# A change to a kernel

A Trainium2 kernel in Tile. Each change is traced through the code before it is run; then its result is given, and at the end why.

## The inputs

From the reference program:

~~~python
D_MODEL = 1024
BATCH = 1
SEQ = 1024
DEPTH = 1
DEC_BATCH = 1
DEC_SEQ = 32
PAST_LEN = 1024
CHUNK = 64
Q_BLOCK = 128
H_A = 8
D_NOPE = 64
D_ROPE = 32
D_VA = 64
D_CQ = 256
D_CKV = 256
ROPE_BASE = 10000.0
H_B = 4
D_HB = 64
W_B = H_B * 2 * D_HB
D_MIX = H_A * D_VA + W_B
D_IN = D_CQ + D_CKV + D_ROPE + 3 * W_B
D_FF = 2816
CONV_W = 3
D_PLE = 256
ALPHA = (2 * DEPTH) ** 0.25
BETA = (8 * DEPTH) ** -0.25
EPS = 1e-5
kernel_name = "hymba_mla_diffattn_convglu_stream_step"
_first_inputs = setup_inputs
_narrow_inputs = setup_inputs
~~~

The reference program's inputs, by name, type and shape:

~~~text
x_prompt: float32 [1, 1024, 1024]
x_sample: float32 [1, 32, 1024]
cache_ckv: float32 [1, 1, 1024, 256]
cache_krope: float32 [1, 1, 1024, 32]
cache_diff_k: float32 [1, 1, 1024, 4, 2, 64]
cache_diff_v: float32 [1, 1, 1024, 4, 128]
state_ffn_conv: float32 [1, 1, 2, 5632]
p_prompt: float32 [1, 1, 1024, 256]
p_sample: float32 [1, 1, 32, 256]
w_in: float32 [1, 1024, 2080]
g_cq: float32 [1, 256]
w_uq: float32 [1, 256, 768]
g_ckv: float32 [1, 256]
w_uk: float32 [1, 256, 512]
w_uv: float32 [1, 256, 512]
lambda_q1: float32 [1, 64]
lambda_k1: float32 [1, 64]
lambda_q2: float32 [1, 64]
lambda_k2: float32 [1, 64]
g_subln: float32 [1, 128]
w_o: float32 [1, 1024, 1024]
ln1_g: float32 [1, 1024]
ln1_b: float32 [1, 1024]
w_up: float32 [1, 1024, 5632]
conv_w: float32 [1, 3, 5632]
conv_b: float32 [1, 5632]
w_down: float32 [1, 2816, 1024]
ln2_g: float32 [1, 1024]
ln2_b: float32 [1, 1024]
w_ple_gate: float32 [1, 1024, 1024]
b_ple_gate: float32 [1, 1024]
w_ple_proj: float32 [1, 256, 1024]
~~~

## The kernel

This version passes the check below. Parts that the changes do not touch are left out, as marked.

~~~python
import math
from contextlib import ExitStack
import concourse.bass as bass
import concourse.tile as tile
from concourse import mybir
from concourse._compat import with_exitstack
F32 = mybir.dt.float32
F32R = mybir.dt.float32r
AF = mybir.ActivationFunctionType
ALU = mybir.AluOpType
AX = mybir.AxisListType
D = 1024
SEQ = 1024
DEC = 32
H_A = 8
H_B = 4
D_FF = 2816
NF = D_FF // 128
ALPHA = 2.0 ** 0.25
EPS = 1e-5
LAM_INIT = 0.8 - 0.6 * math.exp(-0.3 * 0)
SCALE_A = 96.0 ** -0.5
SCALE_B = 64.0 ** -0.5
BIG = 3.0e38
T = 1058
S0 = 1026
NB = ((0, 354), (354, 352), (706, 352))
TOK = [(t * 128, 128) for t in range(8)] + [(S0, DEC)]
@with_exitstack
def layer(ctx: ExitStack, tc: tile.TileContext, a, o):
    nc = tc.nc
    PE, ACT, DVE, POOL, SP = nc.tensor, nc.scalar, nc.vector, nc.gpsimd, nc.sync
    cpool = ctx.enter_context(tc.tile_pool(name="cpool", bufs=1))
    G = ctx.enter_context(tc.tile_pool(name="G", bufs=8))
    WP = ctx.enter_context(tc.tile_pool(name="WP", bufs=6))
    SL = ctx.enter_context(tc.tile_pool(name="SL", bufs=4))
    ST = ctx.enter_context(tc.tile_pool(name="ST", bufs=2))
    SM = ctx.enter_context(tc.tile_pool(name="SM", bufs=4))
    PM = ctx.enter_context(tc.tile_pool(name="PM", bufs=4, space=bass.MemoryType.PSUM))
    PD = ctx.enter_context(tc.tile_pool(name="PD", bufs=2, space=bass.MemoryType.PSUM))
    uid = [0]
    def nm(s):
        uid[0] += 1
        return f"{s}{uid[0]}"
    def gtile(shape, dt=F32R):
        return G.tile(shape, dt, tag="g", name=nm("g"))
    def pair(shape=(128, 2, T), dt=F32R):
        return WP.tile(list(shape), dt, tag="w", name=nm("w"))
    def slab(shape=(128, T), dt=F32):
        return SL.tile(list(shape), dt, tag="s", name=nm("s"))
    def stg(shape=(128, T)):
        return ST.tile(list(shape), F32, tag="t", name=nm("t"))
    def pm(shape=(128, 512)):
        return PM.tile(list(shape), F32, tag="m", name=nm("pm"))
    def pd(shape=(128, 1024)):
        return PD.tile(list(shape), F32, tag="d", name=nm("pd"))
    def small(n, dt=F32, tag=None, bufs=None):
        return SM.tile([128, n], dt, tag=tag or f"sm{n}", name=nm("sm"), bufs=bufs)
    def f(ap):
        return ap.bitcast(F32)
    def sub(eng, out, x, y):
        eng.tensor_tensor(out, x, y, ALU.subtract)
    def split(hi, lo, src, eng=None):
        ACT.copy(hi, src)
        sub(eng or DVE, lo, src, f(hi))
    gate = [None]
    def held(ins):
        if gate[0] is not None:
            tc.add_manual_dep(
                ins.ins,
                gate[0].ins.name,
                mybir.DependencyInfo(mybir.DependencyClass.NoSync, mybir.DependencyReason.DATA),
                reason="not ahead of its phase",
            )
        return ins
    def load(dst, src):
        return held(SP.dma_start(dst, src))
    def zero(ap):
        return held(POOL.memset(ap, 0.0))
    def scale(eng, out, x, s):
        return eng.tensor_scalar(out, x, s, 0.0, ALU.mult, ALU.add)
    def wload(srcs, n, eng=None):
        st = stg()
        for off, width, src in srcs:
            v = st[:, off : off + width]
            if len(src.shape) == 3:
                v = v.rearrange("p (a b) -> p a b", a=src.shape[1])
            load(v, src)
        w = pair()
        split(w[:, 0, :n], w[:, 1, :n], st[:, :n], eng)
        return w
    def three(ps, pairs):
        last = len(pairs) - 1
        for i, (sh, sl, mh, ml) in enumerate(pairs):
            PE.matmul(ps, sh, mh, start=(i == 0), stop=False)
            PE.matmul(ps, sh, ml, start=False, stop=False)
            PE.matmul(ps, sl, mh, start=False, stop=(i == last))
    def sample_rows(ps, st, wk, K, N):
        for k in range(K):
            hi, lo = wk(k)
            PE.matmul(ps[: 2 * DEC, :N], st(k), hi, start=(k == 0), stop=False)
            PE.matmul(ps[: 2 * DEC, :N], st(k), lo, start=False, stop=(k == K - 1))
    def compact(tiles, nk):
        d = small(512, F32R, tag="sam", bufs=1)[:, : nk * 64].rearrange("p (k h c) -> p k h c", k=nk, h=2)
        for i, g in enumerate(tiles):
            kk = min(2, nk - 2 * i)
            ACT.copy(d[:, 2 * i : 2 * i + kk], f(g[:, :kk, :, S0:T]))
        return d.rearrange("p k h c -> p k (h c)")
    def srow():
        return small(512, tag="srow", bufs=2)
    ident = cpool.tile([128, 128], F32, name="ident")
    SP.dma_start(ident, a["c_id"])
    neghalf = cpool.tile([128, 1], F32, name="neghalf")
    POOL.memset(neghalf, -0.5)
    def rstd(out, var, n, scale):
        v = small(n)
        w = v[: out.shape[0], :n]
        DVE.tensor_scalar(w, var, scale, EPS, ALU.mult, ALU.add)
        POOL.tensor_tensor(out, w, neghalf[: out.shape[0], 0:1].to_broadcast([out.shape[0], n]), ALU.pow)
    w_in = a["w_in"].rearrange("(k p) c -> p k c", p=128)
    xT = [gtile([128, 2, 2, T]) for _ in range(4)]
    for g in xT:
        POOL.memset(f(g[:, :, :, 1024:S0]), 0.0)
    def x_in(t):
        c0, n = TOK[t]
        st = stg()
        load(st[:n, :D], a["x_p"][c0 : c0 + n, :] if t < 8 else a["x_s"][:, :])
        for q in range(2):
            ps = pm((128, 4, 128))
            for j in range(4):
                k = 4 * q + j
                PE.transpose(ps[:, j, :n], st[:n, k * 128 : (k + 1) * 128], ident[:n, :n])
            for i in range(2):
                d = xT[2 * q + i]
                split(d[:, :, 0, c0 : c0 + n], d[:, :, 1, c0 : c0 + n], ps[:, 2 * i : 2 * i + 2, :n])
    def xs(k, hl, c0, n):
        return xT[k // 2][:, k % 2, hl, c0 : c0 + n]
    def feat_w(c):
        return wload([(0, 1024, w_in[:, :, c : c + 128])], 1024)
    def feat_block(w, dst, b):
        wv = w[:, :, :1024].rearrange("p h (k c) -> p h k c", k=8)
        c0, n = NB[b]
        ps = pm()
        three(ps[:, :n], [(wv[:, 0, k], wv[:, 1, k], xs(k, 0, c0, n), xs(k, 1, c0, n)) for k in range(8)])
        ACT.copy(dst[:, c0 : c0 + n], ps[:, :n])
    dk = gtile([128, 4, T], F32)
    dq = gtile([128, 4, T], F32)
    for t in (0, 1, 2):
        x_in(t)
# ... lines 150 to 174 left out
    def tok_tile(t, wk, N, out):
        c0, n = TOK[t]
        ps = pm()
        if t < 8:
            three(ps[:, :N], [(xs(k, 0, c0, n), xs(k, 1, c0, n), *wk(k)) for k in range(8)])
            out(ps[:, :N])
        else:
            sample_rows(ps, lambda k: xsam[:, k], wk, 8, N)
            s = srow()
            ACT.copy(s[:DEC, :N], ps[DEC : 2 * DEC, :N])
            DVE.tensor_tensor(s[:DEC, :N], ps[:DEC, :N], s[:DEC, :N], ALU.add)
            out(s[:DEC, :N])
    rows_s = cpool.tile([DEC, 1024], F32, name="rows_s", tag="x4")
# ... lines 188 to 199 left out
        def out_c(ps):
            n = ps.shape[0]
            junk = srow()
            ss = small(2)
            ACT.activation(junk[:n, :256], ps[:, :256], AF.Square, accum_out=ss[:n, 0:1])
            rstd(ss[:n, 1:2], ss[:n, 0:1], 1, 1.0 / 256.0)
            d = (cc[:, t] if t < 8 else cc_s)[:, which * 256 : (which + 1) * 256]
            DVE.scalar_tensor_tensor(d, ps[:, :256], ss[:n, 1:2], gbc[:n, which], ALU.mult, ALU.mult)
            if which:
                ACT.copy(kraw[:n, t], ps[:, 256:288])
                SP.dma_start(o["ckv_p"][t * 128 : (t + 1) * 128, :] if t < 8 else o["ckv_s"], d)
# ... lines 211 to 216 left out
    kr = cpool.tile([128, 9, 32], F32, name="kr")
# ... lines 218 to 229 left out
    lam = cpool.tile([128, 1], F32, name="lam")
# ... lines 231 to 234 left out
    ls = cpool.tile([128, 4], F32, name="ls")
# ... lines 236 to 241 left out
    g8 = cpool.tile([128, 128], F32, name="g8")
    load(g8, a["g_subln"].to_broadcast([128, 128]))
    scale(POOL, g8, g8, 1.0 - LAM_INIT)
    def dk_rows(t):
        c0, n = TOK[t]
        ps = pm((128, 4, 128))
        for h in range(4):
            PE.transpose(ps[:n, h], dk[:, h, c0 : c0 + n], ident)
        s = srow()
        ACT.copy(s[:n], ps[:n].rearrange("p h c -> p (h c)"))
        SP.dma_start(o["dk_p"][c0 : c0 + n, :] if t < 8 else o["dk_s"], s[:n])
    mixB = dq
    col = cpool.tile([128, 4], F32, name="col")
    load(col, a["c_col"])
    coef = cpool.tile([128, 1], F32, name="coef")
    DVE.tensor_scalar(coef, lam, col[:, 3:4], col[:, 2:3], ALU.mult, ALU.add)
    V = {}
    def sb_init():
        V["ds"] = slab()
        load(V["ds"][:, :1056], a["c_ds"])
        V["qbd"] = qbd = slab((128, 4, 2, 128), F32R)
        POOL.memset(f(qbd), 0.0)
        for h in range(4):
            for m in range(2):
                r = m * 64
                c = (h % 2) * 64 + m * 32
                split(qbd[r : r + 64, h, 0, c : c + 32], qbd[r : r + 64, h, 1, c : c + 32], dq[r : r + 64, h, S0:T])
        V["ptc"] = slab((128, 8, 128))
        V["ptl"] = cpool.tile([DEC, 128], F32, name="ptl", tag="ptl")
    def sb_keys(g, q):
        if q == 0:
            V["dkT"] = [pair() for _ in range(2)]
            for i in range(2):
                split(V["dkT"][i][:, 0, 1024:1056], V["dkT"][i][:, 1, 1024:1056], dk[:, 2 * g + i, S0:T])
        st = stg()
        load(st[:, :1024].rearrange("p (k c) -> p k c", k=4),
             a["cache_dk"].rearrange("(k p) c -> p k c", p=128)[:, 4 * q : 4 * q + 4, g * 256 : (g + 1) * 256])
        for i in range(2):
            ps = pm()
            for j in range(4):
                PE.transpose(ps[:, j * 128 : (j + 1) * 128], st[:, j * 256 + i * 128 : j * 256 + (i + 1) * 128], ident)
            cs = slice(512 * q, 512 * q + 512)
            split(V["dkT"][i][:, 0, cs], V["dkT"][i][:, 1, cs], ps)
    def sb_scores(g):
        sb = slab()
        st = small(8, tag="bst", bufs=4)
        qbd, dkT = V["qbd"], V["dkT"]
        for b in range(3):
            c = slice(352 * b, 352 * b + 352)
            ps = pm()
            three(ps[:, :352], [(qbd[:, 2 * g + i, 0], qbd[:, 2 * g + i, 1], dkT[i][:, 0, c], dkT[i][:, 1, c]) for i in range(2)])
            DVE.scalar_tensor_tensor(sb[:, c], V["ds"][:, c], col[:, g : g + 1], ps[:, :352], ALU.mult, ALU.add)
        DVE.reduce_max(st[:, 0:1], sb[:, :1056], AX.X)
        DVE.tensor_scalar(st[:, 1:2], st[:, 0:1], -SCALE_B, None, ALU.mult)
        ACT.activation(sb[:, :1056], sb[:, :1056], AF.Exp, bias=st[:, 1:2], scale=SCALE_B, accum_out=st[:, 2:3])
        DVE.reciprocal(st[:, 3:4], st[:, 2:3])
        DVE.tensor_tensor(st[:, 4:5], st[:, 3:4], coef, ALU.mult)
        scale(POOL, sb[:, :1056], sb[:, :1056], st[:, 4:5])
        V["sb"] = sb
    def sb_turn(g):
        sb = V["sb"]
        for k in range(9):
            n = 128 if k < 8 else DEC
            pt = pm()
            PE.transpose(pt[:n, :128], sb[:, k * 128 : k * 128 + n], ident)
            v = pt[:n, :128].rearrange("p (h m q) -> p h m q", h=2, m=2)
            d = V["ptc"][:, k, g * 64 : (g + 1) * 64] if k < 8 else V["ptl"][:, g * 64 : (g + 1) * 64]
            d = d.rearrange("p (h q) -> p h q", h=2)
            ACT.copy(d, v[:, :, 0])
            DVE.tensor_tensor(d, v[:, :, 1], d, ALU.add)
    def sb_values(k0):
        if k0 == 0:
            V["po"] = pd()
        st = stg()
        load(st[:, :1024].rearrange("p (k c) -> p k c", k=2),
             a["cache_dv"].rearrange("(k p) c -> p k c", p=128)[:, k0 : k0 + 2])
        for j in range(2):
            PE.matmul(V["po"][:, :512], V["ptc"][:, k0 + j], st[:, j * 512 : (j + 1) * 512], start=(k0 + j == 0), stop=False)
    def sb_end():
        po = V["po"]
        PE.matmul(po[:, :512], V["ptl"], dv_s, start=False, stop=True)
        ob = srow()[:, :128]
        for h in range(4):
            ACT.copy(ob[h * 32 : (h + 1) * 32], po[h * 32 : (h + 1) * 32, h * 128 : (h + 1) * 128])
        junk = srow()[:, :128]
        ss = small(2)
        ACT.activation(junk, ob, AF.Square, accum_out=ss[:, 0:1])
        rstd(ss[:, 1:2], ss[:, 0:1], 1, 1.0 / 128.0)
        DVE.scalar_tensor_tensor(ob, ob, ss[:, 1:2], g8, ALU.mult, ALU.mult)
        pt = pm()
        PE.transpose(pt[:, :128], ob, ident)
        ACT.copy(mixB[:, :, S0:T], pt[:, :128].rearrange("p (h q) -> p h q", h=4))
    steps = [sb_init]
    for g in range(2):
        steps += [lambda g=g: sb_keys(g, 0), lambda g=g: sb_keys(g, 1), lambda g=g: sb_scores(g)]
        steps += [lambda t=t: dk_rows(t) for t in (range(0, 4) if g == 0 else range(4, 9))]
        steps += [lambda g=g: sb_turn(g)]
    steps += [lambda k=k: sb_values(k) for k in range(0, 8, 2)]
    dv = gtile([128, 8, 512], F32)
    for blk in range(2):
        wd = [wload([(0, 1024, w_in[:, 4 * i : 4 * i + 4, 1568 + 256 * blk : 1824 + 256 * blk])], 1024) for i in range(2)]
        for t in (8, 0, 1, 2, 3, 4, 5, 6, 7):
            def out_dv(ps, t=t):
                d = dv[:, t] if t < 8 else dv_s
                ACT.copy(d[:, 256 * blk : 256 * blk + 256], ps)
                if blk:
                    SP.dma_start(o["dv_p"][t * 128 : (t + 1) * 128, :] if t < 8 else o["dv_s"], d)
            tok_tile(t, lambda k: tuple(wd[k // 4][:, hl, (k % 4) * 256 : (k % 4 + 1) * 256] for hl in (0, 1)), 256, out_dv)
            if steps:
                steps.pop(0)()
            if blk and steps:
                steps.pop(0)()
    for s in steps:
        s()
    sb_end()
    def softmax_rows(ps, bias, n, sc, out, mx):
        DVE.tensor_tensor_reduce(out, ps, bias, -sc, BIG, ALU.add, ALU.min, mx)
    def chunks(n):
        r = [(c, min(512, n - c)) for c in range(0, n, 512)]
        return [(c, max(w, 256)) for c, w in r]
    hooks = {}
    def hook(n, *fs):
        hooks.setdefault(n, []).extend(fs)
    bm, kq = {}, {}
    def prep_b(h):
        def bias():
            bm[h] = slab()
            if h == 0:
                load(bm[0][:, :1024], a["c_dist"])
            scale(POOL, bm[h][:, :1024], bm[max(h - 1, 0)][:, :1024], 0.25 if h else -2.0)
        def keys(m):
            r, q = m * 64, 64 - m * 64
            t4 = gtile([128, 4, T])
            K, Qh, Ql = t4[:, 0], t4[:, 1], t4[:, 2]
            ACT.copy(K[r : r + 64, :1024], dk[r : r + 64, h, :1024])
            scale(POOL, Qh[r : r + 64, :1024], dq[r : r + 64, h, :1024], 1.0)
            kq[h, m] = (K, Qh, Ql, t4)
        def low(m, c):
            r, q = m * 64, 64 - m * 64
            K, Qh, Ql, t4 = kq[h, m]
            cs = slice(c, c + 512)
            sub(DVE if h == 0 else POOL, Ql[r : r + 64, cs], dq[r : r + 64, h, cs], f(Qh[r : r + 64, cs]))
            sub(DVE if h == 0 else POOL, K[q : q + 64, cs], dk[r : r + 64, h, cs], f(K[r : r + 64, cs]))
            if c:
                SP.dma_start(f(t4[q : q + 64, 1:3, :1024]), f(t4[r : r + 64, 1:3, :1024]))
        return [lambda: (bias(), keys(0)), lambda: low(0, 0), lambda: low(0, 512), lambda: keys(1), lambda: low(1, 0), lambda: low(1, 512)]
    class UnitB:
        group = {}
        def __init__(self, h, i):
            self.h, self.i = h, i
        def front(self):
            h, i = self.h, self.i
            n = 128 * (i + 1)
            if i % 4 == 3:
                UnitB.group[h, i // 4] = small(16, tag="bss", bufs=3)
            ss = UnitB.group[h, i // 4]
            self.p = p2 = pair((128, 2, T), F32)
            st = small(8, tag="bst", bufs=4)
            for m in range(2):
                K, Qh, Ql, _ = kq[h, m]
                ps = pd()
                for c, w in chunks(n):
                    PE.matmul(ps[:, c : c + w], Qh[:, i * 128 : (i + 1) * 128], K[:, c : c + w], start=True, stop=False)
                    PE.matmul(ps[:, c : c + w], Ql[:, i * 128 : (i + 1) * 128], K[:, c : c + w], start=False, stop=True)
                softmax_rows(ps[:, :n], bm[h][:, 896 - 128 * i : 1024], n, SCALE_B, p2[:, m, :n], st[:, m : m + 1])
                acc = ss[:, i % 4 : i % 4 + 1] if m == 0 else st[:, 2:3]
                ACT.activation(p2[:, m, :n], p2[:, m, :n], AF.Exp, bias=st[:, m : m + 1], scale=-1.0, accum_out=acc)
            DVE.reciprocal(st[:, 3:4], st[:, 2:3])
            DVE.tensor_scalar(st[:, 4:5], ss[:, i % 4 : i % 4 + 1], st[:, 3:4], lam[:, 0:1], ALU.mult, ALU.mult)
            DVE.scalar_tensor_tensor(p2[:, 0, :n], p2[:, 1, :n], st[:, 4:5], p2[:, 0, :n], ALU.mult, ALU.add)
        def back(self):
            h, i, p2 = self.h, self.i, self.p
            ss = UnitB.group[h, i // 4]
            if i % 4 == 3:
                UnitB.po = pm((128, 4, 128))
            po = UnitB.po
            pT = slab((128, 8, 128))
            for k0 in range(0, i + 1, 4):
                kn = min(4, i + 1 - k0)
                pt = pm((128, 4, 128))
                for j in range(kn):
                    PE.transpose(pt[:, j], p2[:, 0, (k0 + j) * 128 : (k0 + j + 1) * 128], ident)
                ACT.copy(pT[:, k0 : k0 + kn], pt[:, :kn])
            ii = i % 4
            for k in range(i + 1):
                PE.matmul(po[:, ii], pT[:, k], dv[:, k, h * 128 : (h + 1) * 128], start=(k == 0), stop=(k == i))
            junk = srow()[:, :128]
            ACT.activation(junk, po[:, ii], AF.Square, accum_out=ss[:, 4 + ii : 5 + ii])
            if ii:
                return
            DVE.scalar_tensor_tensor(ss[:, 8:12], ss[:, 0:4], EPS, ss[:, 0:4], ALU.mult, ALU.mult)
            DVE.scalar_tensor_tensor(ss[:, 8:12], ss[:, 4:8], 1.0 / 128.0, ss[:, 8:12], ALU.mult, ALU.add)
            POOL.tensor_tensor(ss[:, 12:16], ss[:, 8:12], neghalf[:, 0:1].to_broadcast([128, 4]), ALU.pow)
            ob = small(512, tag="sam", bufs=1)
            for q in range(4):
                DVE.scalar_tensor_tensor(ob[:, q * 128 : (q + 1) * 128], po[:, q], ss[:, 12 + q : 13 + q], g8, ALU.mult, ALU.mult)
            hook(UnitB.step + 3, lambda: self.finish(ob))
        def finish(self, ob):
            h, half = self.h, self.i // 4
            pt = pm((128, 4, 128))
            for q in range(4):
                PE.transpose(pt[:, q], ob[:, q * 128 : (q + 1) * 128], ident)
            UnitB.last = ACT.copy(mixB[:, h, half * 512 : (half + 1) * 512], pt.rearrange("p a b -> p (a b)"))
    w_uq = a["w_uq"].rearrange("(k p) (h c) -> p k h c", p=128, c=96)
    w_uk = a["w_uk"].rearrange("(k p) c -> p k c", p=128)
    w_uv = a["w_uv"].rearrange("(k p) c -> p k c", p=128)
    SWAP = [(i + 16) % 32 for i in range(32)]
    L = {"vt": {}, "qrp": {}}
    def latent_in(t):
        if t == 0:
            L["cq"], L["ck"] = gtile([128, 2, 2, T]), gtile([128, 2, 2, T])
        c0, n = TOK[t]
        src = cc[:, t] if t < 8 else cc_s
        ps = pm((128, 4, 128))
        for j in range(4):
            PE.transpose(ps[:, j, :n], src[:, j * 128 : (j + 1) * 128], ident[:n, :n])
        for i, d in enumerate((L["cq"], L["ck"])):
            split(d[:, :, 0, c0 : c0 + n], d[:, :, 1, c0 : c0 + n], ps[:, 2 * i : 2 * i + 2, :n])
        if t == 8:
            for d in (L["cq"], L["ck"]):
                ACT.copy(d[:, :, :, 1024:S0], f(d[:, :, :, S0 : S0 + 2]))
    def weights_a(hf):
        h0 = 4 * hf
        L["wq"] = wload(
            [(256 * k, 256, w_uq[:, k, h0 : h0 + 4, 0:64]) for k in range(2)]
            + [(512 + 128 * k, 128, w_uq[:, k, h0 : h0 + 4, 64:96]) for k in range(2)],
            768,
        )
        L["wkv"] = wload(
            [(0, 512, w_uk[:, :, h0 * 64 : h0 * 64 + 256]), (512, 512, w_uv[:, :, h0 * 64 : h0 * 64 + 256])],
            1024,
        )
    def values(hf, t):
        if t == 0:
            L["vt"][hf] = gtile([128, 8, 4, 128])
        vt, wkv, ck = L["vt"][hf], L["wkv"], L["ck"]
        ps = pm()
        three(ps[:, :256], [(ck[:, k, 0, t * 128 : (t + 1) * 128], ck[:, k, 1, t * 128 : (t + 1) * 128],
                             wkv[:, 0, 512 + 256 * k : 768 + 256 * k], wkv[:, 1, 512 + 256 * k : 768 + 256 * k]) for k in range(2)])
        v = ps[:, :256].rearrange("p (h two c) -> p h two c", h=2, two=2)
        d = vt[:, t].rearrange("p (h two) c -> p h two c", two=2)
        for e in range(2):
            split(d[:, :, e, 64 * e : 64 * e + 64], d[:, :, e, 64 - 64 * e : 128 - 64 * e], v[:, :, e])
    def keys_init():
        L["QK"] = QK = [gtile([128, 2, 2, T]) for _ in range(2)]
        L["krs"] = krs = cpool.tile([128, DEC], F32R, name="krs")
        kps = pd()
        for t in range(8):
            PE.transpose(kps[:32, t * 128 : (t + 1) * 128], kr[:, t], ident)
        for e in range(2):
            split(QK[e][64:96, 1, 0, :1024], QK[e][64:96, 1, 1, :1024], kps[:32, :1024])
        kps = pm()
        PE.transpose(kps[:32, :DEC], kr[:DEC, 8], ident[:DEC, :DEC])
        ACT.copy(krs[0:32], kps[:32, :DEC])
        ACT.copy(krs[32:64], kps[:32, :DEC])
        sub(DVE, krs[64:96], kps[:32, :DEC], f(krs[0:32]))
        L["mixA"] = gtile([128, 4, T], F32)
        L["mask"] = slab()
        load(L["mask"][:, :1024], a["c_mask"])
        L["qsn"] = cpool.tile([128, 4, 64], F32, name="qs_nope", tag="y1")
        POOL.memset(L["qsn"], 0.0)
        L["qsr"] = cpool.tile([128, 2, 128], F32R, name="qs_rope", tag="y2")
    def rotary(hf):
        wq, cq = L["wq"], L["cq"]
        qrp = L["qrp"][hf] = pair()
        for c0, n in NB:
            tab = stg()
            load(tab[:, : 2 * n].rearrange("p (a c) -> p a c", a=2), a["c_rq"].rearrange("a p c -> p a c")[:, :, c0 : c0 + n])
            ps = pm()
            three(ps[:, :n], [(wq[:, 0, 512 + 128 * k : 640 + 128 * k], wq[:, 1, 512 + 128 * k : 640 + 128 * k],
                               cq[:, k, 0, c0 : c0 + n], cq[:, k, 1, c0 : c0 + n]) for k in range(2)])
            x, y = srow()[:, :n], srow()[:, :n]
            ACT.copy(y, ps[:, :n])
            DVE.tensor_tensor(x, ps[:, :n], tab[:, :n], ALU.mult)
            DVE.stream_shuffle(y, y, SWAP)
            POOL.tensor_tensor(y, y, tab[:, n : 2 * n], ALU.mult)
            DVE.tensor_tensor(x, x, y, ALU.add)
            split(qrp[:, 0, c0 : c0 + n], qrp[:, 1, c0 : c0 + n], x)
        for j in range(4):
            r = slice(32 * j, 32 * j + 32)
            for part, rows in ((0, 0), (1, 32), (0, 64)):
                ACT.copy(L["qsr"][rows : rows + 32, hf, 32 * j : 32 * j + 32], f(qrp[r, part, S0:T]))
    KB = ((0, 512), (512, 512))
    def prep_a(pr, park):
        hf, pp = pr // 2, pr % 2
        QK, qrp = L["QK"], L["qrp"][hf]
        if park:
            L["park"] = slab()
        j = 2 * pp
        SP.dma_start(f(QK[0][64:96, 0]), f(qrp[32 * j : 32 * j + 32]))
        if not park:
            SP.dma_start(f(QK[1][64:96, 0]), f(qrp[32 * j + 32 : 32 * j + 64]))
        for which in range(2):
            cT = L["ck"] if which else L["cq"]
            ww = L["wkv"] if which else L["wq"]
            for c0, n in KB if which else NB:
                ps = pm()
                three(ps[:, :n], [(ww[:, 0, 256 * k + 128 * pp : 256 * k + 128 * pp + 128],
                                   ww[:, 1, 256 * k + 128 * pp : 256 * k + 128 * pp + 128],
                                   cT[:, k, 0, c0 : c0 + n], cT[:, k, 1, c0 : c0 + n]) for k in range(2)])
                cs = slice(c0, c0 + n)
                split(QK[0][0:64, which, 0, cs], QK[0][0:64, which, 1, cs], ps[0:64, :n])
                if park:
                    ACT.copy(L["park"][64 * which : 64 * which + 64, cs], ps[64:128, :n])
                else:
                    split(QK[1][0:64, which, 0, cs], QK[1][0:64, which, 1, cs], ps[64:128, :n])
                if c0 + n == T:
                    for e in range(2):
                        r = slice(64 * e, 64 * e + 64)
                        ACT.copy(L["qsn"][r, pr, 32 * e : 32 * e + 32], ps[r, S0 - c0 : T - c0])
    def unpark(pr):
        hf, j = pr // 2, 2 * (pr % 2) + 1
        d, src = L["QK"][1], L["park"]
        SP.dma_start(f(d[64:96, 0]), f(L["qrp"][hf][32 * j : 32 * j + 32]))
        for which in range(2):
            s = src[64 * which : 64 * which + 64, :1024]
            h, l = d[0:64, which, 0, :1024], d[0:64, which, 1, :1024]
            scale(POOL, h, s, 1.0)
            if which:
                DVE.tensor_tensor(l, s, f(h), ALU.subtract)
            else:
                sub(POOL, l, s, f(h))
    class UnitA:
        pts = {}
        def __init__(self, h, i):
            self.h, self.i = h, i
        def front(self):
            h, i = self.h, self.i
            n = 128 * (i + 1)
            qk = L["QK"][h % 2]
            Q, K = qk[:96, 0], qk[:96, 1]
            self.p = p = slab() if i % 3 else stg()
            st = small(4, tag="ast", bufs=4)
            ps = pd()
            for c, w in chunks(n):
                three(ps[:, c : c + w], [(Q[:, 0, i * 128 : (i + 1) * 128], Q[:, 1, i * 128 : (i + 1) * 128],
                                          K[:, 0, c : c + w], K[:, 1, c : c + w])])
            softmax_rows(ps[:, :n], L["mask"][:, 896 - 128 * i : 1024], n, SCALE_A, p[:, :n], st[:, 0:1])
            ACT.activation(p[:, :n], p[:, :n], AF.Exp, bias=st[:, 0:1], scale=-1.0, accum_out=st[:, 1:2])
            DVE.reciprocal(st[:, 2:3], st[:, 1:2])
            UnitA.last = scale(POOL, p[:, :n], p[:, :n], st[:, 2:3])
        def back(self):
            h, i, p = self.h, self.i, self.p
            vt = L["vt"][h // 4]
            j, ib = divmod(i, 2)
            kt = 2 * (j + 1)
            if ib:
                UnitA.pts = [pair((128, 2, 4, 256)) for _ in range((kt + 3) // 4)]
            pts = UnitA.pts
            if i in (7, 3):
                UnitA.po = pm()
            po = UnitA.po
            for k0 in range(0, i + 1, 4):
                kn = min(4, i + 1 - k0)
                pt = pm((128, 4, 128))
                for jj in range(kn):
                    PE.transpose(pt[:, jj], p[:, (k0 + jj) * 128 : (k0 + jj + 1) * 128], ident)
                d = pts[k0 // 4]
                split(d[:, 0, :kn, 128 * ib : 128 * ib + 128], d[:, 1, :kn, 128 * ib : 128 * ib + 128], pt[:, :kn])
            if ib:
                POOL.memset(f(pts[-1][:, :, (kt - 1) % 4, 0:128]), 0.0)
                return
            c = 256 * (j % 2)
            for k in range(kt):
                for hl in range(2):
                    PE.matmul(po[:, c : c + 256], vt[:, k, h % 4], pts[k // 4][:, hl, k % 4],
                              start=(k == 0 and hl == 0), stop=(k == kt - 1 and hl == 1))
            if j % 2 == 0:
                e = h % 2
                own, oth = slice(64 * e, 64 * e + 64), slice(64 - 64 * e, 128 - 64 * e)
                d = L["mixA"][own, h // 2, 256 * j : 256 * j + 512]
                ACT.copy(d, po[oth])
                DVE.tensor_tensor(d, po[own], d, ALU.add)
    def sa_query():
        x = pair((128, 2, T), F32)
        L["wukT"] = wukT = x[:, 0, :1024].rearrange("p (a b) -> p a b", a=4)
        st = stg()
        load(st[:, :1024].rearrange("p (k c) -> p k c", k=2), w_uk)
        for k in range(2):
            ps = pm((128, 4, 128))
            for pr in range(4):
                PE.transpose(ps[:, pr], st[:, k * 512 + pr * 128 : k * 512 + pr * 128 + 128], ident)
            ACT.copy(wukT[:, :, k * 128 : (k + 1) * 128], ps)
        L["qab"] = qab = pair((128, 2, 2, 256))
        for k in range(2):
            ps = pm()
# ... lines 628 to 630 left out
    def sa_load():
        L["cth"] = gtile([128, 2, 2, T])
        g = gtile([128, 2, 2, T], F32)
        L["call"] = g[:, 0].rearrange("p a b -> p (a b)")[:, :2048].rearrange("p (k c) -> p k c", k=8)
        L["pta"] = g[:, 1].rearrange("p a b -> p (a b)")[:, :2048].rearrange("p (k c) -> p k c", k=8)
        load(L["call"], a["cache_ckv"].rearrange("(k p) c -> p k c", p=128))
    def sa_keys(k):
        cth, call = L["cth"], L["call"]
        for q in range(2):
            ps = pm()
            for j in range(4):
                PE.transpose(ps[:, j * 128 : (j + 1) * 128], call[:, 4 * q + j, k * 128 : (k + 1) * 128], ident)
            split(cth[:, k, 0, 512 * q : 512 * q + 512], cth[:, k, 1, 512 * q : 512 * q + 512], ps)
        ACT.copy(cth[:, k, :, 1024:1056], f(L["ck"][:, k, :, S0:T]))
    def sa_rotary():
        crs = stg()[:, :256].rearrange("p (k c) -> p k c", k=8)
        load(crs, a["cache_kr"].rearrange("(k p) c -> p k c", p=128))
        krc = L["krc"] = pair()[:, 0]
        kps = pd()
        for t in range(8):
            PE.transpose(kps[:32, t * 128 : (t + 1) * 128], crs[:, t], ident)
        ACT.copy(krc[0:32, :1024], kps[:32])
        ACT.copy(krc[32:64, :1024], kps[:32])
        sub(DVE, krc[64:96, :1024], kps[:32], f(krc[0:32, :1024]))
        ACT.copy(krc[:96, 1024:1056], f(L["krs"][:96]))
        L["ptal"] = cpool.tile([DEC, 256], F32, name="ptal", tag="ptl")
    def sa_scores(g):
        sb = L["sb", g] = slab()
        st = small(8, tag="bst", bufs=4)
        gs = slice(128 * g, 128 * g + 128)
        qab, cth, krc = L["qab"], L["cth"], L["krc"]
        for b in range(3):
            c = slice(352 * b, 352 * b + 352)
            ps = pm()
            PE.matmul(ps[:, :352], L["qsr"][:96, g], krc[:96, c], start=True, stop=False)
            for k in range(2):
                PE.matmul(ps[:, :352], qab[:, k, 0, gs], cth[:, k, 0, c], start=False, stop=False)
                PE.matmul(ps[:, :352], qab[:, k, 0, gs], cth[:, k, 1, c], start=False, stop=False)
                PE.matmul(ps[:, :352], qab[:, k, 1, gs], cth[:, k, 0, c], start=False, stop=(k == 1))
            ACT.copy(sb[:, c], ps[:, :352])
        DVE.reduce_max(st[:, 0:1], sb[:, :1056], AX.X)
        DVE.tensor_scalar(st[:, 1:2], st[:, 0:1], -SCALE_A, None, ALU.mult)
        ACT.activation(sb[:, :1056], sb[:, :1056], AF.Exp, bias=st[:, 1:2], scale=SCALE_A, accum_out=st[:, 2:3])
        DVE.reciprocal(st[:, 3:4], st[:, 2:3])
        scale(POOL, sb[:, :1056], sb[:, :1056], st[:, 3:4])
    def sa_turn(g):
        sb = L["sb", g]
        gs = slice(128 * g, 128 * g + 128)
        for k0 in range(0, 8, 4):
            pt = pm((128, 4, 128))
            for j in range(4):
                PE.transpose(pt[:, j], sb[:, (k0 + j) * 128 : (k0 + j + 1) * 128], ident)
            ACT.copy(L["pta"][:, k0 : k0 + 4, gs], pt)
        pt = pm()
        PE.transpose(pt[:DEC, :128], sb[:, 1024:1056], ident)
        ACT.copy(L["ptal"][:, gs], pt[:DEC, :128])
    def sa_values(k):
        if k == 0:
            L["ola"] = srow()
        ps = pm()
        for j in range(8):
            PE.matmul(ps[:, :256], L["call"][:, j, k * 128 : (k + 1) * 128], L["pta"][:, j], start=(j == 0), stop=False)
        PE.matmul(ps[:, :256], cc_s[:, 256 + k * 128 : 384 + k * 128], L["ptal"], start=False, stop=True)
        ACT.copy(L["ola"][:, k * 256 : (k + 1) * 256], ps[:, :256])
    def sa_end():
        wv = stg()
        load(wv[:, :1024].rearrange("p (k c) -> p k c", k=2), w_uv)
        ola = L["ola"]
        ps = pm()
        for pr in range(4):
            for k in range(2):
                PE.matmul(ps[:, pr * 64 : pr * 64 + 64], wv[:, k * 512 + pr * 128 : k * 512 + pr * 128 + 128],
                          ola[:, k * 256 + pr * 64 : k * 256 + pr * 64 + 64], start=(k == 0), stop=(k == 1))
        v = ps[:, :256].rearrange("p (pr e q) -> p pr e q", pr=4, e=2)
        for e in range(2):
            ACT.copy(L["mixA"][64 * e : 64 * e + 64, :, S0:T], v[64 * e : 64 * e + 64, :, e])
    units = [UnitB(h, i) for h in range(4) for i in range(7, -1, -1)]
    units += [UnitA(h, i) for h in range(8) for i in range(7, -1, -1)]
    def open_gate():
        gate[0] = UnitB.last
    for h in range(3):
        for k, st in enumerate(prep_b(h + 1)):
            hook(8 * h + 1 + k, st)
    for t in range(9):
        hook(24 + t // 2, lambda t=t: latent_in(t))
    hook(24, open_gate, lambda: weights_a(0))
    hook(27, keys_init)
    hook(28, lambda: rotary(0))
    hook(30, lambda: prep_a(0, False))
    for t in range(8):
        hook(31, lambda t=t: values(0, t))
    for pr in range(1, 4):
        base = 32 + 16 * pr
        if pr == 2:
            hook(base - 14, lambda: weights_a(1))
            for t in range(8):
                hook(base - 12 + t // 2, lambda t=t: values(1, t))
            hook(base - 8, lambda: rotary(1))
        hook(base - 5, lambda pr=pr: prep_a(pr, True))
        hook(base + 3, lambda pr=pr: unpark(pr))
    for n, s in enumerate((sa_load, sa_query, lambda: sa_keys(0), lambda: sa_keys(1), sa_rotary, lambda: sa_scores(0),
                           lambda: sa_scores(1), lambda: sa_turn(0), lambda: sa_turn(1), lambda: sa_values(0), lambda: sa_values(1), sa_end)):
        hook(84 + n, s)
    for st in prep_b(0):
        st()
    LAG = 3
    for n in range(len(units) + LAG):
        UnitB.step = n
        for s in hooks.get(n, ()):
            s()
        if n < len(units):
            units[n].front()
        if n >= LAG:
            units[n - LAG].back()
    mixA = L["mixA"]
    gate[0] = UnitA.last
    acc = [gtile([128, 4, 1024], F32) for _ in range(2)]
    acc_s = cpool.tile([DEC, 1024], F32, name="acc_s", tag="x4")
    def arow(t):
        return acc[t // 4][:, t % 4] if t < 8 else acc_s
    hT = [gtile([128, 2, 2, T]) for _ in range(4)]
    order = (8, 7, 6, 5, 4, 3, 2, 1, 0)
    def mix_in(t):
        c0, n = TOK[t]
        for i in range(4):
            src = (mixA if i < 2 else mixB)[:, 2 * (i % 2) : 2 * (i % 2) + 2, c0 : c0 + n]
            split(hT[i][:, :, 0, c0 : c0 + n], hT[i][:, :, 1, c0 : c0 + n], src)
    mix_in(8)
    msam = compact(hT, 8)
    w_o = a["w_o"].rearrange("(k p) c -> p k c", p=128)
    lng = slab()
    lnb = slab()
    load(lng[:, :D], a["ln1_g"].to_broadcast([128, D]))
    load(lnb[:, :D], a["ln1_b"].to_broadcast([128, D]))
    def hs(k, hl, c0, n):
        return hT[k // 2][:, k % 2, hl, c0 : c0 + n]
    def proj_rows(t, wk, N, K=8, st=hs):
        c0, n = TOK[t]
        ps = pm()
        if t < 8:
            three(ps[:, :N], [(st(k, 0, c0, n), st(k, 1, c0, n), *wk(k)) for k in range(K)])
            return ps[:, :N], None
        sample_rows(ps, lambda k: msam[:, k], wk, K, N)
        return ps[:DEC, :N], ps[DEC : 2 * DEC, :N]
    def wo_block(c, N):
        return [wload([(0, 1024, w_o[:, i * (1024 // N) : (i + 1) * (1024 // N), c : c + N])], 1024) for i in range(8 * N // 1024)]
    def wo_at(ws, N):
        per = 1024 // N
        return lambda k: tuple(ws[k // per][:, hl, (k % per) * N : (k % per + 1) * N] for hl in (0, 1))
    def residual(t, c, N, ps, ps2, x):
        n = TOK[t][1]
        d = arow(t)[:n, c : c + N]
        DVE.scalar_tensor_tensor(d, x, ALPHA, ps, ALU.mult, ALU.add)
        if ps2 is not None:
            lo = small(512, tag="srow", bufs=2)
            ACT.copy(lo[:n, :N], ps2)
            DVE.tensor_tensor(d, d, lo[:n, :N], ALU.add)
    def xload(t, c, N):
        n = TOK[t][1]
        st = stg()
        load(st[:n, :N], a["x_p"][t * 128 : (t + 1) * 128, c : c + N] if t < 8 else a["x_s"][:, c : c + N])
        return st[:n, :N]
    def norm(r, n, g, b):
        bs = small(12, tag="bn")
        mv = small(4, tag="mv")
        for i in range(2):
            DVE.bn_stats(bs[:n, 6 * i : 6 * i + 6], r[:, 512 * i : 512 * i + 512])
        DVE.bn_aggr(mv[:n, 0:2], bs[:n].rearrange("p (a b) -> p a b", a=2))
        rstd(mv[:n, 2:3], mv[:n, 1:2], 1, 1.0)
        DVE.tensor_scalar(r, r, mv[:n, 0:1], mv[:n, 2:3], ALU.subtract, ALU.mult)
        POOL.tensor_tensor(r, r, g[:n, :D], ALU.mult)
        POOL.tensor_tensor(r, r, b[:n, :D], ALU.add)
# ... lines 803 to 812 left out
    def h_rows(t):
        x = xload(t, 512, 512)
        for i in (2, 3):
            ps, ps2 = proj_rows(t, wo_at(wb[i], 256), 256)
            residual(t, 256 * i, 256, ps, ps2, x[:, 256 * (i - 2) : 256 * (i - 1)])
        norm(arow(t)[: TOK[t][1]], TOK[t][1], lng, lnb)
    def h_cols(t):
        c0, n = TOK[t]
        r = arow(t)[:n]
        ps = pd((128, 8, 128))
        for j in range(8):
            PE.transpose(ps[:, j, :n], r[:, j * 128 : (j + 1) * 128], ident[:n, :n])
        for i in range(4):
            d = hT[i]
            split(d[:, :, 0, c0 : c0 + n], d[:, :, 1, c0 : c0 + n], ps[:, 2 * i : 2 * i + 2, :n])
        scale(POOL, r, r, ALPHA)
    NM = 2 * NF
    cp = cpool.tile([128, 6, NM], F32, name="cp", tag="y1")
# ... lines 831 to 838 left out
    ucol = cpool.tile([128, 4, NM], F32, name="ucol", tag="y2")
    w_up = a["w_up"].rearrange("(k p) c -> p k c", p=128)
    w_dn = a["w_down"].rearrange("(k p) c -> p k c", p=128)
    def up_w(m):
        return wload([(0, 1024, w_up[:, :, m * 128 : (m + 1) * 128])], 1024)
    def up_block(w, U, b):
        wv_ = w[:, :, :1024].rearrange("p h (k c) -> p h k c", k=8)
        c0, n = NB[b]
        ps = pm()
        three(ps[:, :n], [(wv_[:, 0, k], wv_[:, 1, k], hs(k, 0, c0, n), hs(k, 1, c0, n)) for k in range(8)])
        ACT.copy(U[:, 2 + c0 : 2 + c0 + n], ps[:, :n])
    def up_slab():
        U = slab((128, T + 2))
        held(POOL.memset(U[:, 0:2], 0.0))
        return U
    def conv(m, U):
        ACT.copy(U[:, S0 : S0 + 2], cp[:, 4:6, m])
        POOL.tensor_copy(ucol[:, 0:2, m], U[:, 1024:1026])
        POOL.tensor_copy(ucol[:, 2:4, m], U[:, T : T + 2])
        z = slab()
        DVE.tensor_scalar(z, U[:, 0:T], cp[:, 0, m : m + 1], cp[:, 3, m : m + 1], ALU.mult, ALU.add)
        for j in (1, 2):
            DVE.scalar_tensor_tensor(z, U[:, j : j + T], cp[:, j, m : m + 1], z, ALU.mult, ALU.add)
        return z
    def up(m):
        w = up_w(m)
        U = up_slab()
        for b in (2, 1, 0):
            up_block(w, U, b)
        return conv(m, U)
    groups = [list(range(i, min(i + 4, NF))) for i in range(0, NF, 4)]
    acts = {}
    UnitF = [None]
    def glu(fi, zg=None):
        zg = up(fi) if zg is None else zg
        ACT.activation(zg, zg, AF.Gelu)
        zv = up(NF + fi)
        UnitF[0] = DVE.tensor_tensor(zg, zg, zv, ALU.mult)
        return zg
    def keep(fi, zg):
        if fi % 2 == 0:
            acts[fi // 2] = gtile([128, 2, 2, T])
        d = acts[fi // 2][:, fi % 2]
        split(d[:, 0], d[:, 1], zg)
# ... lines 883 to 885 left out
        at = lambda i: acts[fs[i] // 2][:, fs[i] % 2]
# ... lines 887 to 897 left out
    def wdown(fs):
        return [wload([(0, 1024, w_dn[:, fi])], 1024) for fi in fs]
    NLAG = 2
# ... lines 901 to 917 left out
    def down(fs, ws):
        asam = compact([acts[fi // 2] for fi in fs[::2]], len(fs))
        for t in order:
            for c in (0, 512):
                down_rows(t, fs, ws, c, asam)
# ... lines 923 to 936 left out
        st = stg()
# ... lines 938 to 959 left out
    def p_in(t):
        c0, n = TOK[t]
        st = stg()
        load(st[:n, :256], a["p_p"][t * 128 : (t + 1) * 128, :] if t < 8 else a["p_s"])
        ps = pm((128, 4, 128))
        for k in range(2):
            PE.transpose(ps[:, k, :n], st[:n, k * 128 : (k + 1) * 128], ident[:n, :n])
        for k in range(2):
            split(pT[k][:, 0, c0 : c0 + n], pT[k][:, 1, c0 : c0 + n], ps[:, k, :n])
    h2 = {}
    def y_norm(t):
        for c in (0, 512):
            down_rows(t, fs, ws, c, asam)
        norm(arow(t)[: TOK[t][1]], TOK[t][1], tabs[:, 0], tabs[:, 1])
    def y_cols(t):
        n = TOK[t][1]
        r = arow(t)[:n]
        h2[t] = [slab((128, 8, 128), F32R) for _ in range(2)]
        ps = pd((128, 8, 128))
        for j in range(8):
            PE.transpose(ps[:, j, :n], r[:, j * 128 : (j + 1) * 128], ident[:n, :n])
        split(h2[t][0][:, :, :n], h2[t][1][:, :, :n], ps[:, :, :n])
# ... lines 982 to 1005 left out
_NAMES = {
# ... lines 1007 to 1019 left out
_OUTS = [
# ... lines 1021 to 1061 left out
def kernel(**inputs):
# ... lines 1063 to 1071 left out
    for k, v in data.items():
        arrays[f"in_{k}"] = v
        a[k] = nc.dram_tensor(f"in_{k}", v.shape, _mybir.dt.from_np(v.dtype), kind="ExternalInput").ap()
    for k, s, _ in _OUTS:
        o[k] = nc.dram_tensor(f"out_{k}", s, F32, kind="ExternalOutput").ap()
# ... lines 1077 to 1081 left out
~~~

## The check

Each version is built for the chip and then run in the instruction-level simulator with its race detector on. The run must end, and the outputs must be finite and agree with the reference within bounds. A version can fail by a data race, a semaphore race, a deadlock, NaN or inf, wrong values, a read of memory that it has not written, or a refusal by the build. The simulator fills memory that was never written with NaN and refuses most reads of bytes that still belong to an earlier tile. Tile gives a tile its slot at its first write; tiles of one tag take their slots in the order in which the code first writes them, while other ready work may be reordered; a deadlock over slots is found when the kernel is built.

## Change 1, to the kernel above

~~~diff
--- before.py
+++ after.py
@@ -79,16 +79,20 @@
         return held(POOL.memset(ap, 0.0))
     def scale(eng, out, x, s):
         return eng.tensor_scalar(out, x, s, 0.0, ALU.mult, ALU.add)
-    def wload(srcs, n, eng=None):
+    def stage(srcs):
         st = stg()
         for off, width, src in srcs:
             v = st[:, off : off + width]
             if len(src.shape) == 3:
                 v = v.rearrange("p (a b) -> p a b", a=src.shape[1])
             load(v, src)
+        return st
+    def parts(st, n, eng=None):
         w = pair()
         split(w[:, 0, :n], w[:, 1, :n], st[:, :n], eng)
         return w
+    def wload(srcs, n, eng=None):
+        return parts(stage(srcs), n, eng)
     def three(ps, pairs):
         last = len(pairs) - 1
         for i, (sh, sl, mh, ml) in enumerate(pairs):
@@ -337,6 +341,36 @@
         steps += [lambda t=t: dk_rows(t) for t in (range(0, 4) if g == 0 else range(4, 9))]
         steps += [lambda g=g: sb_turn(g)]
     steps += [lambda k=k: sb_values(k) for k in range(0, 8, 2)]
+    bm, kq = {}, {}
+    def prep_b(h):
+        def bias():
+            bm[h] = slab()
+            if h == 0:
+                load(bm[0][:, :1024], a["c_dist"])
+            scale(POOL, bm[h][:, :1024], bm[max(h - 1, 0)][:, :1024], 0.25 if h else -2.0)
+        def keys(m):
+            r, q = m * 64, 64 - m * 64
+            if h:
+                t4 = gtile([128, 4, T])
+                K, Q = t4[:, 0], t4[:, 1:3]
+            else:
+                if m == 0:
+                    V["k0"] = pair()
+                K, Q = V["k0"][:, m], pair()
+            Qh, Ql = Q[:, 0], Q[:, 1]
+            ACT.copy(K[r : r + 64, :1024], dk[r : r + 64, h, :1024])
+            scale(POOL, Qh[r : r + 64, :1024], dq[r : r + 64, h, :1024], 1.0)
+            kq[h, m] = (K, Qh, Ql, Q)
+        def low(m, c):
+            r, q = m * 64, 64 - m * 64
+            K, Qh, Ql, Q = kq[h, m]
+            cs = slice(c, c + 512)
+            sub(DVE if h == 0 else POOL, Ql[r : r + 64, cs], dq[r : r + 64, h, cs], f(Qh[r : r + 64, cs]))
+            sub(DVE if h == 0 else POOL, K[q : q + 64, cs], dk[r : r + 64, h, cs], f(K[r : r + 64, cs]))
+            if c:
+                SP.dma_start(f(Q[q : q + 64, :, :1024]), f(Q[r : r + 64, :, :1024]))
+        return [lambda: (bias(), keys(0)), lambda: low(0, 0), lambda: low(0, 512), lambda: keys(1), lambda: low(1, 0), lambda: low(1, 512)]
+    steps += prep_b(0)
     dv = gtile([128, 8, 512], F32)
     for blk in range(2):
         wd = [wload([(0, 1024, w_in[:, 4 * i : 4 * i + 4, 1568 + 256 * blk : 1824 + 256 * blk])], 1024) for i in range(2)]
@@ -362,29 +396,6 @@
     hooks = {}
     def hook(n, *fs):
         hooks.setdefault(n, []).extend(fs)
-    bm, kq = {}, {}
-    def prep_b(h):
-        def bias():
-            bm[h] = slab()
-            if h == 0:
-                load(bm[0][:, :1024], a["c_dist"])
-            scale(POOL, bm[h][:, :1024], bm[max(h - 1, 0)][:, :1024], 0.25 if h else -2.0)
-        def keys(m):
-            r, q = m * 64, 64 - m * 64
-            t4 = gtile([128, 4, T])
-            K, Qh, Ql = t4[:, 0], t4[:, 1], t4[:, 2]
-            ACT.copy(K[r : r + 64, :1024], dk[r : r + 64, h, :1024])
-            scale(POOL, Qh[r : r + 64, :1024], dq[r : r + 64, h, :1024], 1.0)
-            kq[h, m] = (K, Qh, Ql, t4)
-        def low(m, c):
-            r, q = m * 64, 64 - m * 64
-            K, Qh, Ql, t4 = kq[h, m]
-            cs = slice(c, c + 512)
-            sub(DVE if h == 0 else POOL, Ql[r : r + 64, cs], dq[r : r + 64, h, cs], f(Qh[r : r + 64, cs]))
-            sub(DVE if h == 0 else POOL, K[q : q + 64, cs], dk[r : r + 64, h, cs], f(K[r : r + 64, cs]))
-            if c:
-                SP.dma_start(f(t4[q : q + 64, 1:3, :1024]), f(t4[r : r + 64, 1:3, :1024]))
-        return [lambda: (bias(), keys(0)), lambda: low(0, 0), lambda: low(0, 512), lambda: keys(1), lambda: low(1, 0), lambda: low(1, 512)]
     class UnitB:
         group = {}
         def __init__(self, h, i):
@@ -432,7 +443,7 @@
             DVE.scalar_tensor_tensor(ss[:, 8:12], ss[:, 0:4], EPS, ss[:, 0:4], ALU.mult, ALU.mult)
             DVE.scalar_tensor_tensor(ss[:, 8:12], ss[:, 4:8], 1.0 / 128.0, ss[:, 8:12], ALU.mult, ALU.add)
             POOL.tensor_tensor(ss[:, 12:16], ss[:, 8:12], neghalf[:, 0:1].to_broadcast([128, 4]), ALU.pow)
-            ob = small(512, tag="sam", bufs=1)
+            ob = srow() if h == 3 else small(512, tag="sam", bufs=1)
             for q in range(4):
                 DVE.scalar_tensor_tensor(ob[:, q * 128 : (q + 1) * 128], po[:, q], ss[:, 12 + q : 13 + q], g8, ALU.mult, ALU.mult)
             hook(UnitB.step + 3, lambda: self.finish(ob))
@@ -460,17 +471,19 @@
         if t == 8:
             for d in (L["cq"], L["ck"]):
                 ACT.copy(d[:, :, :, 1024:S0], f(d[:, :, :, S0 : S0 + 2]))
-    def weights_a(hf):
-        h0 = 4 * hf
-        L["wq"] = wload(
-            [(256 * k, 256, w_uq[:, k, h0 : h0 + 4, 0:64]) for k in range(2)]
-            + [(512 + 128 * k, 128, w_uq[:, k, h0 : h0 + 4, 64:96]) for k in range(2)],
-            768,
+    def stage_q(hf):
+        hs_ = slice(4 * hf, 4 * hf + 4)
+        L["sq"] = stage(
+            [(256 * k, 256, w_uq[:, k, hs_, 0:64]) for k in range(2)]
+            + [(512 + 128 * k, 128, w_uq[:, k, hs_, 64:96]) for k in range(2)]
         )
-        L["wkv"] = wload(
-            [(0, 512, w_uk[:, :, h0 * 64 : h0 * 64 + 256]), (512, 512, w_uv[:, :, h0 * 64 : h0 * 64 + 256])],
-            1024,
-        )
+    def stage_kv(hf):
+        cs = slice(256 * hf, 256 * hf + 256)
+        L["skv"] = stage([(0, 512, w_uk[:, :, cs]), (512, 512, w_uv[:, :, cs])])
+    def parts_q():
+        L["wq"] = parts(L["sq"], 768)
+    def parts_kv():
+        L["wkv"] = parts(L["skv"], 1024)
     def values(hf, t):
         if t == 0:
             L["vt"][hf] = gtile([128, 8, 4, 128])
@@ -496,11 +509,14 @@
         ACT.copy(krs[32:64], kps[:32, :DEC])
         sub(DVE, krs[64:96], kps[:32, :DEC], f(krs[0:32]))
         L["mixA"] = gtile([128, 4, T], F32)
-        L["mask"] = slab()
-        load(L["mask"][:, :1024], a["c_mask"])
         L["qsn"] = cpool.tile([128, 4, 64], F32, name="qs_nope", tag="y1")
         POOL.memset(L["qsn"], 0.0)
         L["qsr"] = cpool.tile([128, 2, 128], F32R, name="qs_rope", tag="y2")
+    def mask_in():
+        L["mask"] = SM.tile([128, 1024], mybir.dt.bfloat16, tag="sam", name="mask", bufs=1)
+        st = stg()
+        load(st[:, :1024], a["c_mask"])
+        POOL.tensor_copy(L["mask"], st[:, :1024])
     def rotary(hf):
         wq, cq = L["wq"], L["cq"]
         qrp = L["qrp"][hf] = pair()
@@ -570,7 +586,7 @@
             n = 128 * (i + 1)
             qk = L["QK"][h % 2]
             Q, K = qk[:96, 0], qk[:96, 1]
-            self.p = p = slab() if i % 3 else stg()
+            self.p = p = slab() if i % 4 else stg()
             st = small(4, tag="ast", bufs=4)
             ps = pd()
             for c, w in chunks(n):
@@ -713,35 +729,41 @@
             hook(8 * h + 1 + k, st)
     for t in range(9):
         hook(24 + t // 2, lambda t=t: latent_in(t))
-    hook(24, open_gate, lambda: weights_a(0))
+    hook(24, open_gate, lambda: stage_q(0), lambda: stage_kv(0))
+    hook(26, parts_q)
+    hook(27, parts_kv)
     hook(27, keys_init)
     hook(28, lambda: rotary(0))
-    hook(30, lambda: prep_a(0, False))
+    hook(30, mask_in, lambda: prep_a(0, False))
     for t in range(8):
         hook(31, lambda t=t: values(0, t))
     for pr in range(1, 4):
         base = 32 + 16 * pr
         if pr == 2:
-            hook(base - 14, lambda: weights_a(1))
+            hook(base - 14, lambda: stage_kv(1))
+            hook(base - 12, parts_kv, lambda: stage_q(1))
+            hook(base - 10, parts_q)
             for t in range(8):
-                hook(base - 12 + t // 2, lambda t=t: values(1, t))
+                hook(base - 11 + t // 2, lambda t=t: values(1, t))
             hook(base - 8, lambda: rotary(1))
         hook(base - 5, lambda pr=pr: prep_a(pr, True))
         hook(base + 3, lambda pr=pr: unpark(pr))
     for n, s in enumerate((sa_load, sa_query, lambda: sa_keys(0), lambda: sa_keys(1), sa_rotary, lambda: sa_scores(0),
                            lambda: sa_scores(1), lambda: sa_turn(0), lambda: sa_turn(1), lambda: sa_values(0), lambda: sa_values(1), sa_end)):
         hook(84 + n, s)
-    for st in prep_b(0):
-        st()
-    LAG = 3
-    for n in range(len(units) + LAG):
+    waiting = []
+    for n in range(len(units)):
         UnitB.step = n
         for s in hooks.get(n, ()):
             s()
-        if n < len(units):
-            units[n].front()
-        if n >= LAG:
-            units[n - LAG].back()
+        units[n].front()
+        waiting.append(units[n])
+        while len(waiting) > (2 if n < 8 or n >= 32 else 3):
+            waiting.pop(0).back()
+    for n, u in enumerate(waiting):
+        for s in hooks.get(len(units) + n, ()):
+            s()
+        u.back()
     mixA = L["mixA"]
     gate[0] = UnitA.last
     acc = [gtile([128, 4, 1024], F32) for _ in range(2)]
~~~

### Trace

1. Hunks in order.
 - `wload` becomes `stage` (tag t, 2 slots) plus `parts` (tag w, 6 slots).
 - `prep_b(0)` joins `steps`. For h=0, K and Q now sit in three `pair()` tiles (tag w) instead of two g tiles.
 - `ob` for h==3 moves from tag sam (1 slot) to srow (2 slots).
 - `weights_a` is split into `stage_q`, `stage_kv`, `parts_q` and `parts_kv`.
 - The mask becomes a bf16 [128,1024] tile in sam, written by POOL from a `stg`.
 - UnitA's `p` takes `stg` when i%4==0, otherwise `slab` (tag s, 4 slots).
 - Hooks move, and the lag becomes 2 for n<8 and n>=32, and 3 between.

2. Steps arithmetic. The list holds 1 init, 8 entries for g=0, 9 for g=1, 4 value steps and 6 prep steps, so 28. Block 0 pops 9 (ending with `sb_turn(0)`). Block 1 pops 18, and `for s in steps: s()` runs the last, `low(1, 512)`. `prep_b(0)` is therefore complete before `units[0].front()`. `bm`, `kq` and `V` are all defined before the lambdas run.

3. Who writes the h=0 operands? `keys(0)` creates `V["k0"]`, and `keys(1)` takes its plane 1. For m=0, `ACT.copy(K[0:64, :1024]` writes the high part and the `sub` writes K[64:128]; both halves c=0 and c=512 run. `Qh` and `Ql` get rows 0:64, then `SP.dma_start(f(Q[q : q + 64, :, :1024]), ...)` fills rows 64:128 of both planes. For m=1 the rows swap. The matmuls read columns below 1024 only (n=128 reads 256). Every byte is covered. For h>0, `Q = t4[:, 1:3]` is the same region as before. The DVE inputs `dk[r..]` and `K[r..]` start on the same partition, so the different-quadrant hazard does not arise.

4. Could h=0 values be overwritten through `mixB = dq`? `finish` for h=0 writes dq[:,0] from hook 8 on, while its reads are in `prep_b(0)`, earlier in program order. Tile orders the write after those reads.

5. Slots of g in the dv phase: at least xT (4), dk, dq and dv are live, and the source of `cc` is not printed. The early prep adds no g tile, so that pressure does not grow.

6. Slots of w, early. At `keys(0)`, wd of block 1 holds 2, and dkT of g=1 is dead after `sb_scores(1)`. Adding k0, Q0 and Q1 makes 5. For n<8, front n leaves p of n-2, n-1 and n live: 3+3=6, exactly full, then `back` of n-2 releases one. At n=8 the three key tiles are dead after front(7) and p6, p7, p8 live. At n=9 four p tiles live. It fits.

7. Slots of w at 24 to 33. Hook 26 adds wq (p23..p25 live, 4), front(26) makes 5. Hook 27 adds wkv, and front(27) makes 6. Hook 28 adds qrp: p25..p27 plus three make 6, so p28 is a seventh. Is that a deadlock? p28's first write waits for p25, whose last readers are the transposes of back(25). These need pm and s slots, not w, and nothing of p28, so they proceed as ready work.

8. Hook 31: `values` writes vt[0], whose g slot may need kq[3]'s release by front(31), while its `pm` tiles may fill ahead of back(28). Does front(31) need p31 in w first? Its matmuls write only `pd` tiles, and two exist. p30 gets its slot from back(27), whose pm tiles precede those of `values`. Both score matmuls can run without p31, kq[3] is released, and vt[0] proceeds. The cycle is open.

9. Slots of s. In the decoder part ds, qbd, ptc and sb fill 4. bm[0] comes after the `sb_values` steps, when ds, qbd and sb are dead. In UnitA with lag 2, three p tiles live at most (i=7,6,5 or 3,2,1) plus park (hooks 43 to 51, 59 to 67 and 75 to 83), so 4.

10. Hooks 89 and 90: sb0, then p89, then sb1 join p88, so four. Front(90) has i=5 and wants a fifth slab. It waits for p88, released by back(88), later in the code. back(88) takes pm and w tiles (qab and krc live, wukT dead) and no s slot. The pd tile held by front(90) does not block it. At 91, `sa_turn(0)` also frees sb0. No cycle.

11. Slots of t. Hook 24 stages two tiles; no `stg` appears until `parts_q` at 26 and `parts_kv` at 27, then `rotary(0)` at 28. At 50 skv takes one and p51 (i=4) the other; at 52 `parts_kv` reads skv before `stage_q(1)` writes. p51 is released at 53 and sq at 54. `rotary(1)` at 56 has p55 live and one slot for its three tables in turn. At 85, 88 and 95 at most one p tile is beside one staging tile. It holds.

12. Tag sam. h=2's last unit is 23: back at 26, finish at 29, mask written at 30, first read at front(32), last at front(95), and `compact(hT, 8)` follows. Within h=0, unit 3 goes back at n=5 with finish at 8; unit 7 goes back at 10 with finish at 13; unit 11 goes back at 14. No two overlap.

13. Tag srow with `ob`. Unit 27's ob is made at n=30 and finished at hook 33; junk tiles of back(28), (29), (30) use the other slot one after another. Unit 31 goes back at n=33, after that finish, and finishes at 36. `rotary` needs both slots only at 28 and 56. No collision.

14. Weight names. wkv(1) replaces wkv(0) at 52; the last old use is `prep_a(1)` at 43. `values(1, t)` starts at 53 and `prep_a(2)` is at 59. wq(1) at 54 precedes `rotary(1)` at 56. qrp[0] is last used by `unpark(1)` at 51. `open_gate` at 24 finds `UnitB.last` from hook 21.

15. Mask as bf16: 1024×2 = 2048 bytes, equal to the old sam tile. POOL casts SBUF to SBUF, which is legal. DVE reads one PSUM and one SBUF input, within the limit of one PSUM tensor input that the Trainium skill gives in "PSUM — Partial Sum Buffer". Does rounding hurt? `_constants` is left out; the name and its use as an additive bias suggest 0 and a large negative, which bf16 keeps well enough. Output and sum stay fp32.

16. Tail. Units 94 and 95 remain in `waiting` and get `back`; hooks end at 95. All 96 units are finished.

17. Weighing: no certain fault appears. The tightest points are the w count of 6 in n<8 and the fifth slab at front(90), closed by `waiting.pop(0).back()` needing no s slot. What remains open is the unseen mask values and the builder's scheduling. The forecast is a pass.

Verdict before the run: it passes the check (chance of passing: 83 in 100).

### Result

The version passed the check.

## Why change 1 passed

A near version deadlocked:

~~~text
DeadlockException: Deadlock detected!
Tile sm570_3813 (needed by I-3814, InstTensorScalarPtr from kernel.py::450) is waiting for a slot of tag 'sam' of pool 'SM' (bufs=1); all of that tag's slots are held by mask_3514.
Tile pd618_4049 (needed by I-4050, InstMatmult from kernel.py::99) is waiting for a slot of tag 'd' of pool 'PD' (bufs=2); all of that tag's slots are held by pd603_3990, pd610_4018.
If the tiles on a line above must be live at the same time, raise bufs= for their tag or give some of them another tag.
  line 1097, in kernel: with _tile.TileContext(nc, schedule_with_timeline_sim=True) as tc:
~~~

From that version to this one (the hunks that bear on the fault; 6 others are left out):

~~~diff
--- before.py
+++ after.py
@@ -446,5 +444,5 @@
             DVE.scalar_tensor_tensor(ss[:, 8:12], ss[:, 4:8], 1.0 / 128.0, ss[:, 8:12], ALU.mult, ALU.add)
             POOL.tensor_tensor(ss[:, 12:16], ss[:, 8:12], neghalf[:, 0:1].to_broadcast([128, 4]), ALU.pow)
-            ob = small(512, tag="sam", bufs=1)
+            ob = srow() if h == 3 else small(512, tag="sam", bufs=1)
             for q in range(4):
                 DVE.scalar_tensor_tensor(ob[:, q * 128 : (q + 1) * 128], po[:, q], ss[:, 12 + q : 13 + q], g8, ALU.mult, ALU.mult)
@@ -512,11 +510,12 @@
         sub(DVE, krs[64:96], kps[:32, :DEC], f(krs[0:32]))
         L["mixA"] = gtile([128, 4, T], F32)
+        L["qsn"] = cpool.tile([128, 4, 64], F32, name="qs_nope", tag="y1")
+        POOL.memset(L["qsn"], 0.0)
+        L["qsr"] = cpool.tile([128, 2, 128], F32R, name="qs_rope", tag="y2")
+    def mask_in():
         L["mask"] = SM.tile([128, 1024], mybir.dt.bfloat16, tag="sam", name="mask", bufs=1)
         st = stg()
         load(st[:, :1024], a["c_mask"])
         POOL.tensor_copy(L["mask"], st[:, :1024])
-        L["qsn"] = cpool.tile([128, 4, 64], F32, name="qs_nope", tag="y1")
-        POOL.memset(L["qsn"], 0.0)
-        L["qsr"] = cpool.tile([128, 2, 128], F32R, name="qs_rope", tag="y2")
     def rotary(hf):
         wq, cq = L["wq"], L["cq"]
@@ -737,5 +735,5 @@
     hook(27, keys_init)
     hook(28, lambda: rotary(0))
-    hook(30, lambda: prep_a(0, False))
+    hook(30, mask_in, lambda: prep_a(0, False))
     for t in range(8):
         hook(31, lambda t=t: values(0, t))
~~~

The change could most easily have broken on tag `sam`, which has one slot. The mask now lives there, and `softmax_rows` reads it from `front(32)` to `front(95)`.

In the near version the mask was made in `keys_init` at hook 27. Every `ob` of `UnitB` was still `small(512, tag="sam", bufs=1)`, including the two for h=3, which are first written later. The message shows this: sm570, needed by an `InstTensorScalarPtr`, waits for `sam`, held by `mask_3514`. The message names line 450, and in the hunk that starts at line 446 that line is `DVE.scalar_tensor_tensor(ob[...`, so the tile is an `ob`; it is likely the first one for h=3. The mask cannot be released before the last UnitA front, and those fronts queue behind the stalled work. The `pd` line is likely a consequence.

The rule is Tile's. By the check's text a tile takes its slot at first write, in code order; Tile releases the slot only after every access to the tile, and the message shows `mask_3514` still holding its slot.

Here `ob = srow() if h == 3 else small(512, tag="sam", bufs=1)` removes every `sam` request between the mask's first and last use. `mask_in` at hook 30 follows h=2's last `finish` at hook 29. In `srow`, unit 27's `ob` lives from n=30 to hook 33, before unit 31's at n=33, so one slot stays for `junk`. A separate run of the near version with only the `ob` line changed: not run.

On a chip. No chip run of this version is shown, and a pass in the simulator leaves that open.

The trace in hindsight. The forecast was right. Steps 12 and 13 decided it: `sam` is free before the mask, and both h=3 `ob` tiles fit in `srow`.

Two false statements. Step 12, "Within h=0 ... unit 11 goes back at 14": unit 11 is h=1, i=4; the time 14 is right. Step 17 names "the w count of 6 in n<8" among the tightest points, but step 7's own count is higher: wq, wkv, qrp, p25, p26, p27 and p28 want seven of six slots. Step 17 also leaves out `sam`, where the near version failed.

Step 15 guessed the mask values from left-out `_constants`; the result settles that bf16 serves for them in this check. Step 5 lacked the source of `cc`. The slot doubts of steps 7, 8 and 10 are settled by the build.

To carry over. When a long-lived tile moves into a one-slot tag, list every tile of that tag first written between its first write and its last read, including those made in delayed `back` calls; where they must be live at the same time as it, raise `bufs=` for the tag or give them another tag.
